# A change to a kernel

A Trainium2 kernel in raw Bass. Each change is traced through the code before it is run; then its result is given, and at the end why.

## The inputs

From the reference program:

~~~python
D_MODEL = 1024
BATCH = 1
SEQ = 1024
DEPTH = 1
PLE_DIM = 256
D_POOL = D_MODEL // 2
POOL_WINDOWS = (2, 4, 8, 16)
N_POOL_GROUPS = len(POOL_WINDOWS)
POOL_GROUP_DIM = D_POOL // N_POOL_GROUPS
SB_HEADS = 8
SB_HEAD_DIM = 64
D_SB = SB_HEADS * SB_HEAD_DIM
Q_BLOCK = 128
D_FF = ((8 * D_MODEL // 3 + 255) // 256) * 256
D_IN = D_POOL + 3 * D_SB + 2 * D_MODEL
RMS_EPS = 1e-6
ML_H = 4
ML_HD = D_MODEL // 8
ML_W = ML_H * ML_HD
ML_CONV = 4
ML_CHUNK = 64
ATT_H = 8
ATT_KV = 2
ATT_HD = 64
ATT_W = ATT_H * ATT_HD
WINDOW = 128
ATT_BLOCK = WINDOW
ROPE_THETA = 10000.0
MIX_W = ML_W + ATT_W
IN_COLS = 4 * ML_W + 2 * ML_H + ATT_W + 2 * ATT_KV * ATT_HD
D_FF_2 = 2816
FFN_CONV = 3
N_MOD = 6
_drawn_inputs = setup_inputs
def setup_inputs(seed=0):
    out = dict(first_inputs(seed))
    for name, value in second_inputs(seed + 1).items():
        if name != "x":
            out[name + "_2"] = value
    return out
def setup_inputs(seed=0):
    import zlib
    import numpy as np
    out = dict(_drawn_inputs(seed))
    spreads = {}
    factors = {'norm_mix': 4.479,
     'pool_scale': 6.354,
     'norm_ffn': 4.471,
     'norm_ple': 200.0,
     'norm_final': 2.759,
     'pre_mix_g_2': 3.991,
     'ml_conv_b_2': 64.0,
     'ml_i_b_2': 200.0,
     'ml_norm_g_2': 24.983,
     'attn_sinks_2': 51.912,
     'attn_norm_g_2': 15.416,
     'post_mix_g_2': 10.343,
     'pre_ffn_g_2': 2.919,
     'ffn_conv_b_2': 7.697,
     'post_ffn_g_2': 11.192}
    for name, (base, spread) in spreads.items():
        noise = np.random.default_rng([zlib.crc32(name.encode()), seed]).standard_normal(out[name].shape)
        drawn = base * np.exp(spread * noise) if base else spread * noise
        out[name] = __import__('jax').numpy.asarray(drawn.astype(out[name].dtype))
    for name, factor in factors.items():
        out[name] = (out[name] * factor).astype(out[name].dtype)
    return out
~~~

## The kernel

This version passes the check below. Parts that the changes do not touch are left out, as marked.

~~~python
from contextlib import ExitStack
import numpy as np
import concourse.bass as bass
from concourse import mybir
F32 = mybir.dt.float32
F32R = mybir.dt.float32r
BF16 = mybir.dt.bfloat16
ACT = mybir.ActivationFunctionType
ALU = mybir.AluOpType
AX = mybir.AxisListType
P = 128
T = 1024
# ... lines 13 to 15 left out
HALF = 512
NH = T // HALF
# ... lines 18 to 33 left out
    at = 0
# ... lines 35 to 58 left out
    half = AT_DIM // 2
# ... lines 60 to 75 left out
SHARED = {name: place for place, names in {
    "sigmoids": ("fail", "beta"),
# ... lines 78 to 107 left out
        self.at = {}
# ... lines 109 to 114 left out
    def of(self, name, key, by=1):
        place, sem = self.sem(name)
        self.value[place] += by
        assert (name, key) not in self.at, (name, key)
        self.at[name, key] = self.value[place]
        return sem, by
# ... lines 121 to 123 left out
    def wait_ge(self, name, key):
        place, sem = self.signals.sem(name)
        known = self.signals.known
        value = known[name, key] if known else 1
        if self.past.get(place, 0) < value:
            self.past[place] = value
            self.engine.wait_ge(sem, value)
    def own(self, name):
        place, sem = self.signals.sem(name)
        value = self.signals.value[place]
        if self.past.get(place, 0) < value:
            self.past[place] = value
            self.engine.wait_ge(sem, value)
class Pairs:
    def __init__(self, mem):
        self.mem, self.n, self.place, self.emptied = mem, 0, {}, [()] * 4
    def take(self, use, emptied):
# ... lines 141 to 143 left out
        before, self.emptied[i] = self.emptied[i], emptied
        return before
# ... lines 146 to 206 left out
    for kind, at in FF_ORDER:
# ... lines 208 to 225 left out
    for at in range(PLAIN):
        units.append(("w_gate2", io["w_up_b"][at]))
        units.append(("w_up2", io["w_up_b"][KF + at]))
    for kind, at in FF_ORDER[PLAIN:]:
# ... lines 230 to 236 left out
def mixing_chunks():
    chunks = []
    for j in range(4):
        for g, par, before in ((1, 0, False), (1, 0, True), (1, 1, False), (1, 1, True), (0, 0, False), (0, 1, False)):
            for n in range(4 * g, 4 * g + 4):
                chunks.append((j, par, g, before, n, 0, 4) if before else (j, par, g, before, n, 4 * g, n - 4 * g + 1))
    return chunks
CHUNKS = mixing_chunks()
PER_PAIR = len(CHUNKS) // 4
QUADS = [CHUNKS[i][:4] for i in range(0, len(CHUNKS), 4)]
SUMS = [(j, par, g) for j, par, g, before in QUADS if g == 0 or before]
def chunk_where(fits):
    return max(i for i, (j, par, g, before, _, first, _) in enumerate(CHUNKS) if fits(j, par, g, first // 4))
def quad_where(fits):
    return max(q for q, (j, par, g, _) in enumerate(QUADS) if fits(j, par, g))
# ... lines 252 to 254 left out
def two_blocks(nc, io, known=None):
    with ExitStack() as ctx:
        S = Signals(nc, ctx, known)
# ... lines 258 to 262 left out
                   "b": {entry: back_first + 2 * at for at, entry in enumerate(FF_ORDER)}}
        lead = {"a": ff_first % 2, "b": back_first % 2}
        def sb_in(scope, name, shape, dt=F32):
            return scope.enter_context(nc.sbuf_tensor(name, shape, dt))
        def sb(name, shape, dt=F32):
            return sb_in(ctx, name, shape, dt)
        consts = sb("consts", [P, N_CONST])
        vecs = sb("vecs", [P, N_VEC])
        ident_bf = sb("ident_bf", [P, P], BF16)
        causal_bf = sb("causal_bf", [P, P], BF16)
        mod = sb("mod", [P, 6 * KD])
        gain = sb("gain", [P, 4 * KD])
        final_gain = sb("final_gain", [P, 4, KD])
        eps_col = sb("eps_col", [P, 2])
        w_raw = sb("w_raw", [P, 2, 1024])
        w_hi = sb("w_hi", [P, 2, 1024], F32R)
        w_lo = sb("w_lo", [P, 2, 1024], F32R)
        tmp = sb("tmp_mem", [P, 2, T])
        norm_row = sb("norm_row", [P, T])
        h_hi = sb("h_hi", [P, KD, T], F32R)
        h_lo = sb("h_lo", [P, KD, T], F32R)
        psum = ctx.enter_context(nc.psum_tensor("psum_mem", [P, 8, HALF], F32))
        pairs = Pairs(psum)
        first = ExitStack()
        x_first = sb_in(first, "x_first", [P, KD, T])
        masks = sb_in(first, "masks", [P, P])
        first.close()
        outer = ExitStack()
        raw = ExitStack()
        yb_raw = sb_in(raw, "yb_raw", [P, 4, T])
# ... lines 293 to 305 stand in the diff
        raw.close()
        ya_lo = sb_in(outer, "ya_lo", [P, 4, T], F32R)
        yb_hi = sb_in(outer, "yb_hi", [P, 4, T], F32R)
        yb_lo = sb_in(outer, "yb_lo", [P, 4, T], F32R)
        ya_hi = sb_in(outer, "ya_hi", [P, 4, T], F32R)
        PAD = 16
        pool_scope = ExitStack()
        u_mem = [sb_in(pool_scope, f"u_mem{i}", [P, T + 128])[:, 0:PAD + T] for i in range(3)]
        pl_hi = [sb_in(pool_scope, f"pl_hi{i}", [P, T], F32R) for i in range(2)]
        pl_lo = [sb_in(pool_scope, f"pl_lo{i}", [P, T], F32R) for i in range(2)]
        pool_scope.close()
        merged = sb_in(outer, "merged", [P, KD, T])
        ada_raw = [sb_in(outer, f"ada_raw{i}", [P, HALF]) for i in range(2)] + [merged[:, KD - 1, HALF:T]]
        ada_sum = [sb_in(outer, f"ada_sum{i}", [P, HALF]) for i in range(2)]
        c_silu = sb_in(outer, "c_silu", [P, KD])
        outer.close()
        resident = ExitStack()
        x1 = sb_in(resident, "x_block1", [P, KD, T])
        ff1 = ExitStack()
        form_hi_mem = sb_in(ff1, "form_hi", [P, 3, KH, HALF], F32R)
        form_lo_mem = sb_in(ff1, "form_lo", [P, 3, KH, HALF], F32R)
        with ExitStack() as forms:
            form_raw = sb_in(forms, "form_raw", [P, 8, HALF])
        hid_hi_a = sb_in(ff1, "hid_hi_a", [P, FFN_GROUP, T], F32R)
        hid_lo_a = sb_in(ff1, "hid_lo_a", [P, FFN_GROUP, T], F32R)
        w_sums = sb_in(ff1, "w_sums", [P, 2, HALF])
        parts = sb_in(ff1, "parts", [P, 2, HALF])
        ff1.close()
        ple = ExitStack()
        p_hi = sb_in(ple, "p_hi", [P, 2, T], F32R)
# ... lines 336 to 355 left out
        CHUNK_ROWS = slice(64, 96)
# ... lines 357 to 364 left out
        at = ExitStack()
# ... lines 366 to 372 left out
        HG = AT_H // AT_KV
# ... lines 374 to 416 left out
        with ExitStack() as raws:
            sb_in(raws, "before_back_raw", [P, 3, KH, HALF])
            back_raw = sb_in(raws, "back_raw", [P, 3, KH, HALF])
        back_hi_mem = sb_in(ys, "back_form_hi", [P, 3, KH, HALF], F32R)
        back_lo_mem = sb_in(ys, "back_form_lo", [P, 3, KH, HALF], F32R)
        hid_hi_b = sb_in(ys, "hid_hi_b", [P, FFN_GROUP, T], F32R)
        hid_lo_b = sb_in(ys, "hid_lo_b", [P, FFN_GROUP, T], F32R)
        back_sums = sb_in(ys, "back_w_sums", [P, 2, HALF])
# ... lines 425 to 436 left out
        def const(name, n=P, rows=P):
            return consts[0:rows, CONST[name]:CONST[name] + n]
        def vec(name, i=0, n=1):
            return vecs[:, VEC[name] + i:VEC[name] + i + n]
        def half_of(n):
            return slice(n * HALF, (n + 1) * HALF)
        def head_rows(par):
            return slice(64 * par, 64 * par + 64)
        def block_of(b):
            return slice(b * P, (b + 1) * P)
        def bank(b):
            return psum[:, b, :]
        carried = {i for i, (_, _, g, before, _, _, _) in enumerate(CHUNKS) if g == 1 and not before}
# ... lines 450 to 462 left out
        def form_hi(j, k, of="a"):
# ... lines 464 to 468 left out
        def form_lo(j, k, of="a"):
# ... lines 470 to 474 left out
        def two_rows(q, late=0):
            return slice(KH * late + 2 * q, KH * late + 2 * q + 2)
# ... lines 477 to 480 left out
        def w_slot(mem, slot, of="a"):
            return mem[:, (slot // 2) ^ lead[of], half_of(slot % 2)]
        def w_source(j, of="a"):
# ... lines 484 to 504 left out
        at_end = {
            "first": [("inv", ("a", 1, "square")), ("inv_v", ("a", 1)), ("sum", ("a", 1)), ("row_v", ("a", 5))],
            "attn": [("y", len(SUMS) - 1), ("weight_lo", LAST), ("mixed", len(QUADS) - 1)],
        }
        def tensor(e):
# ... lines 510 to 521 left out
            def project(use, n, rhs, emptied, blocks=range(KD), beside=0, row_read=None):
# ... lines 523 to 526 left out
                for at, b in enumerate(blocks):
                    high, low = w_hi[:, i, block_of(b)], w_lo[:, i, block_of(b)]
                    x_high, x_low, events = rhs[at]
                    x_event, low_event = events
                    for part, (wt, x) in enumerate(((high, x_high), (high, x_low), (low, x_high))):
                        w.wait_ge(*(low_event if part == 1 else x_event))
                        w.wait_ge("w_lo" if part == 2 else "w_hi", n)
# ... lines 534 to 543 left out
            def one(name, use, rhs, emptied, blocks=range(KD), row_read=None):
                for _ in project(use, take(name), rhs, emptied, blocks, row_read=row_read):
# ... lines 546 to 555 left out
            def sum_partitions(stage, row, emptied, event=None, beside=0):
                use = ("sum", stage)
                for before in pairs.take(use, emptied):
                    w.wait_ge(*before)
# ... lines 560 to 565 left out
            def halved(use, n, half, rhs, blocks=range(KD)):
                i, cols = n % 2, half_of(half)
                for at, b in enumerate(blocks):
                    high, low = w_hi[:, i, block_of(b)], w_lo[:, i, block_of(b)]
                    x_high, x_low, events = rhs(at, half)
                    x_event, low_event = events
                    for part, (wt, x) in enumerate(((high, x_high), (high, x_low), (low, x_high))):
                        w.wait_ge(*(low_event if part == 1 else x_event))
                        w.wait_ge("w_lo" if part == 2 else "w_hi", n)
# ... lines 575 to 585 left out
            def turn(out, in_, rows=P):
                ident = consts[0:rows, CONST["ident"]:CONST["ident"] + rows]
# ... lines 588 to 595 left out
            def turn_values(j, half):
# ... lines 597 to 600 left out
                for b in range(4):
                    made = turn(bank(6 + half)[:, block_of(b)], v_raw[:, block_of(b)])
                made.then_inc(*S.of("v_turned", (j, half)))
            def qkv_steps(j):
                for part in range(3):
                    n = take("w_qkv")
                    i = n % 2
                    for half in range(NH):
# ... lines 609 to 614 left out
                        for k in range(KD):
                            high, low = w_hi[:, i, block_of(k)], w_lo[:, i, block_of(k)]
                            e.matmul(out, high, h_hi[:, k, cols], start=k == 0, stop=False, skip_group_check=True)
                            e.matmul(out, high, h_lo[:, k, cols], start=False, stop=False, skip_group_check=True)
                            w.wait_ge("w_lo", n)
# ... lines 620 to 627 left out
                            yield
                            turn_values(j, half)
            def pool_steps():
                for g in range(2):
                    n = take("w_u")
                    i = n % 2
                    for half in range(NH):
                        out, cols = bank(6 + half), half_of(half)
                        if g == 0:
                            w.wait_ge("v_lo", (3, half, 1))
                        else:
                            w.wait_ge("u_raw", half)
                        w.wait_ge("w_hi", n)
                        for k in range(KD):
                            high, low = w_hi[:, i, block_of(k)], w_lo[:, i, block_of(k)]
                            e.matmul(out, high, h_hi[:, k, cols], start=k == 0, stop=False, skip_group_check=True)
                            e.matmul(out, high, h_lo[:, k, cols], start=False, stop=False, skip_group_check=True)
                            w.wait_ge("w_lo", n)
                            made = e.matmul(out, low, h_hi[:, k, cols], start=False, stop=k == KD - 1,
                                            skip_group_check=True)
                            if k == KD - 1:
                                made.then_inc(*S.of("u_full", (g, half)))
                                if half == NH - 1:
                                    unit_end[n] = ("u_full", (g, half))
                            yield
                            yield
            def score(i):
                j, par, g, before, n, first, blocks = CHUNKS[i]
                z = bank(i % 2)[:, 0:blocks * P]
                if i >= 2:
# ... lines 658 to 672 stand in the diff
                    made = e.matmul(z[:, (blocks - 1) * P:], ident_bf[:, :], causal_bf[:, :], start=False, stop=True,
                                    skip_group_check=True)
                made.then_inc(*S.of("z", i))
            def turn_weights(i):
                blocks = CHUNKS[i][6]
                w.wait_ge("weight", i)
                if i >= 2:
                    w.wait_ge("weight_lo", i - 2)
                for b in range(blocks):
                    made = turn(bank(2 + i % 2)[:, block_of(b)], beta[i % 4][:, block_of(b)])
                made.then_inc(*S.of("weight_turned", i))
            def mix(q, b):
                j, par, g, before = QUADS[q]
                o, c0 = sum_of(q), 0 if before else b * P
                out, v = bank(4 + o % 2)[:, c0:HALF], v_parts[j % 2][:, (0 if before else 4 * g) + b, par, :]
                begins, ends = b == 0 and not (g == 1 and before), b == 3 and not (g == 1 and not before)
                for half in range(NH):
                    w.wait_ge("v_lo", (j, half, 1))
                w.wait_ge("weight_hi", 4 * q + 3)
                if begins:
                    if o >= 2:
                        w.wait_ge("y", o - 2)
                    else:
                        w.wait_ge("inv_m", ("a", 1))
                e.matmul(out, v, weight_hi[q % 2][:, b, c0:HALF], start=begins, stop=False, skip_group_check=True)
                w.wait_ge("weight_lo", 4 * q + 3)
                made = e.matmul(out, v, weight_lo[q % 2][:, b, c0:HALF], start=False, stop=ends, skip_group_check=True)
                if b == 3:
                    made.then_inc(*S.of("mixed", q))
            for half in (1, 0):
# ... lines 703 to 731 left out
            def modulation(q):
# ... lines 733 to 736 left out
                for j in range(KH):
                    made = e.matmul(pairs.whole(use)[:, j:j + 1], ada_sum[q % 2][:, block_of(j)], const("ones", 1),
# ... lines 739 to 775 left out
            def product(i, j, blocks=range(KH), of="a"):
# ... lines 777 to 784 left out
                for k in blocks:
                    high, low = (w_slot(mem, slot, of)[:, block_of(k)] for mem in (w_hi, w_lo))
                    for part, (wt, x) in enumerate(((high, form_hi(j, k, of)), (high, form_lo(j, k, of)),
# ... lines 788 to 792 left out
                        w.wait_ge("w_lo" if part == 2 else "w_hi", (PAIR_OF[of], i, j))
                        made = e.matmul(out, wt, x, start=j <= DIFF_3 and k == 0 and part == 0,
                                        stop=k == KH - 1 and part == 2, skip_group_check=True)
                if blocks[-1] == KH - 1:
# ... lines 797 to 813 left out
            def down(g, of="a"):
                high_mem, high_end = (hid_hi_a, hid_hi_last) if of == "a" else (hid_hi_b, hid_hi_end)
                low_mem, low_end = (hid_lo_a, hid_lo_last) if of == "a" else (hid_lo_b, hid_lo_end)
                for m in range(KD):
# ... lines 818 to 821 left out
                    for i in range(FFN_GROUP):
                        n = g * FFN_GROUP + i
                        high, low = (w_slot(mem, slot, of)[:, block_of(m % 2 * FFN_GROUP + i)] for mem in (w_hi, w_lo))
                        x_high = hidden_first(high_mem, high_end, n)
                        x_low = hidden_first(low_mem, low_end, n)
                        for part, (wt, x) in enumerate(((high, x_high), (high, x_low), (low, x_high))):
                            w.wait_ge("hid_lo" if part == 1 else "hid_hi", (of, n))
                            w.wait_ge("w_lo" if part == 2 else "w_hi", (SLOTS_OF[of], g, slot))
# ... lines 830 to 951 left out
            for b in range(NB):
                made = turn(pairs.whole(use)[:, block_of(b)], tmp[:, 1, block_of(b)])
            made.then_inc(*S.of("full", use))
            turns, to_turn = [], []
            def beside_steps():
                emptied = [("v_at", 0), ("v_at", 0)]
                for s in BESIDE:
                    n = take("w_gates" if s == GATES else "w_ml")
                    i = n % 2
                    for step in range(KD):
# ... lines 962 to 965 left out
                        for k in (k0, k0 + 1):
                            high, low, cols = w_hi[:, i, block_of(k)], w_lo[:, i, block_of(k)], half_of(half)
# ... lines 968 to 971 left out
                            w.wait_ge("w_lo", n)
# ... lines 973 to 981 left out
            def turn_values():
                if to_turn:
# ... lines 984 to 987 left out
                    for b in range(4):
                        made = turn(bank(5)[:, block_of(b)], tmp[:, s % 2, block_of(4 * half + b)])
                    made.then_inc(*S.of("vg_turned", (s, half)))
                    turns.append(("vg_out", (s, half)))
            def attend_scores(n, g):
                first = P if n == 0 else 0
                k0, width = (n - 1) * P + first, 2 * P - first
# ... lines 995 to 999 left out
                for i in range(HG // 2):
                    cols = slice(i * 2 * P, i * 2 * P + width)
                    for b in range(2):
                        h, rows = g * HG + 2 * i + b, head_rows(b)
                        w.wait_ge("q_at", h // 2)
                        w.wait_ge("k_both", (g, b))
                        e.matmul(bank(b)[:, cols], q_at[h // 2][rows, block_of(n)], k_both[g][rows, k0:k0 + width],
# ... lines 1007 to 1012 left out
            def attend_mix(n, g, filler):
                first = P if n == 0 else 0
                k0, width = (n - 1) * P + first, 2 * P - first
                kbs = range(width // P)
                for hp in range(HG // 2):
# ... lines 1018 to 1023 left out
                    for hh in range(2):
                        w.wait_ge("prob", (n, g, 2 * hp + hh))
                        for kb in kbs:
                            made = turn(bank(b)[:, hh * 2 * P + kb * P:hh * 2 * P + (kb + 1) * P],
                                        prob[g][2 * hp + hh][:, block_of(kb)])
# ... lines 1029 to 1044 left out
            def attend_out(n):
# ... lines 1046 to 1049 left out
                for j in range(4):
                    made = turn(bank(5)[:, block_of(j)], o_tok[n % 2][:, block_of(j)])
# ... lines 1052 to 1093 left out
            def chunk_scores(c):
# ... lines 1095 to 1098 left out
                for h in range(ML_H):
                    w.wait_ge("qk_ml", h)
                    w.wait_ge("qk_ml", 4 + h)
                    made = e.matmul(bank(0)[:, block_of(h)], k_ml[h][:, block_of(c)], q_ml[h][:, block_of(c)],
# ... lines 1103 to 1110 left out
                for h in range(ML_H):
                    made = turn(bank(5)[:, block_of(h)], k_ml[h][:, block_of(c)])
# ... lines 1113 to 1145 left out
            def chunk_out(c):
# ... lines 1147 to 1154 left out
                for h in range(ML_H):
                    made = turn(bank(5)[:, block_of(h)], h_norm[c % 2][:, h, :])
# ... lines 1157 to 1268 left out
            for half in range(NH):
                for m in range(KD):
# ... lines 1271 to 1275 left out
                    for k in range(FFN_GROUP):
                        x_high, x_low = hid_hi_end[:, k, :], hid_lo_end[:, k, :]
                        high, low = (w_slot(mem, slot, "b")[:, block_of(m % 2 * FFN_GROUP + k)] for mem in (w_hi, w_lo))
                        for part, (wt, x) in enumerate(((high, x_high), (high, x_low), (low, x_high))):
                            w.wait_ge("hid_lo" if part == 1 else "hid_hi", ("b", HID_LAST + k))
                            w.wait_ge("w_lo" if part == 2 else "w_hi", ("down2", N_GROUPS - 1, slot))
# ... lines 1282 to 1291 left out
        def scalar(e):
            w = Await(S, e)
            taken, done = [0], [0]
            def ahead(n):
                while done[0] < min(taken[0] + n, len(units)):
                    c = done[0]
                    done[0] += 1
                    i, width = c % 2, unit_width[c]
# ... lines 1300 to 1302 left out
                    e.copy(w_hi[:, i, 0:width], w_raw[:, i, 0:width]).then_inc(*S.of("w_hi", c))
# ... lines 1304 to 1345 left out
            def cut_q(j, half, par):
                rows, cols = head_rows(par), half_of(half)
                w.wait_ge("raw", (j, 0, half))
                if j > 0:
                    w.wait_ge("z", chunk_where(lambda j2, par2, g, keys: (j2, par2, g) == (j - 1, par, half)))
                e.copy(q_both[par][rows, cols], tmp[rows, 0, cols]).then_inc(*S.of("q_hi", (j, half, par)))
            def cut_k(j, half, par):
                rows, cols = head_rows(par), half_of(half)
                w.wait_ge("raw", (j, 1, half))
                if j > 0:
                    w.wait_ge("z", chunk_where(lambda j2, par2, g, keys: (j2, par2, keys) == (j - 1, par, half)))
                e.copy(k_twice[par][rows, cols], tmp[rows, 1, cols]).then_inc(*S.of("k_hi", (j, half, par)))
                e.copy(k_twice[par][head_rows(1 - par), cols],
                       tmp[rows, 1, cols]).then_inc(*S.of("k_twice", (j, half, par)))
            def take_values(j, half):
# ... lines 1361 to 1363 left out
                keys = bank(6 + half).rearrange("p (b h d) -> p b h d", b=4, h=2)
                for par in range(2):
                    e.copy(v_parts[j % 2][:, 4 * half:4 * half + 4, par, head_rows(par)],
                           keys[:, :, par, :]).then_inc(*S.of("v_hi", (j, half, par)))
# ... lines 1368 to 1370 left out
                    for half in range(NH):
                        for k in range(KD):
                            yield
                        if part == 2:
                            yield
                            take_values(j, half)
            def pool_steps():
                for g in range(2):
                    unit()
                    for half in range(NH):
                        for k in range(KD):
                            yield
                            yield
                        if g == 0:
                            w.wait_ge("u_full", (g, half))
                            w.wait_ge("q_lo", (3, 0, 1))
                            e.copy(tmp[:, 0, half_of(half)], bank(6 + half)).then_inc(*S.of("u_raw", half))
            for par in range(2):
                cut_q(0, 1, par)
                cut_k(0, 1, par)
            for half in (1, 0):
                take_values(0, half)
            filler = iter(())
            for i in range(len(CHUNKS) + MIX_AFTER + 5):
                j, step = divmod(i, PER_PAIR)
                if step == 0 and j < 4:
                    for _ in filler:
                        pass
                    filler = qkv_steps(j + 1) if j < 3 else pool_steps()
                if i < len(CHUNKS):
# ... lines 1401 to 1409 stand in the diff
                    e.activation(beta[i % 4][:, 0:width], z, ACT.Sigmoid, bias=0.0,
                                 scale=1.0).then_inc(*S.of("beta", i))
                next(filler, None)
                if 0 <= i - 2 < len(CHUNKS):
                    t = i - 2
                    n, blocks, q = CHUNKS[t][4], CHUNKS[t][6], t // 4
                    w.wait_ge("weight_turned", t)
                    if q >= 2:
                        w.wait_ge("mixed", q - 2)
                    e.copy(weight_hi[q % 2][:, 0:blocks, block_of(n % 4)],
                           bank(2 + t % 2)[:, 0:blocks * P].rearrange("p (b t) -> p b t", t=P)
                           ).then_inc(*S.of("weight_hi", t))
                if i in carried:
                    n, first = CHUNKS[i][4], HALF - CHUNKS[i][6] * P
                    w.wait_ge("left", i)
                    e.copy(carry[:, n % 4:n % 4 + 1], left[i % 3][:, first:first + 1]).then_inc(*S.of("carry", i))
                q, b = divmod(i - 4 - MIX_AFTER, 4)
                if b == 3 and q >= 0 and QUADS[q][:3] in SUMS and (QUADS[q][2] == 0 or QUADS[q][3]):
                    o = sum_of(q)
                    j2, par, g = SUMS[o]
                    rows, cols = head_rows(par), half_of(g)
                    w.wait_ge("mixed", q)
                    e.copy(yb_raw[rows, j2, cols],
                           bank(4 + o % 2)[head_rows(1 - par), :]).then_inc(*S.of("y_part", o))
                next(filler, None)
                if j < 3 and step in (16, 17):
                    cut_q(j + 1, 1, step - 16)
                elif j < 3 and step in (18, 19):
                    cut_k(j + 1, 1, step - 18)
                elif j < 4 and step in (0, 1):
# ... lines 1440 to 1444 left out
            for event in at_end["attn"]:
# ... lines 1446 to 1482 left out
            for m in range(KD):
# ... lines 1484 to 1486 left out
                for b, name in enumerate(("g_a", "g_b")):
# ... lines 1488 to 1491 left out
                    e.activation(g, g, ACT.Sigmoid, bias=0.0, scale=1.0).then_inc(*S.of("g_sig", (m, b)))
# ... lines 1493 to 1665 left out
            for m in range(6):
# ... lines 1667 to 1689 left out
                e.activation(s, s, ACT.Sigmoid, bias=0.0, scale=1.0).then_inc(*S.of("pg_sig", m))
# ... lines 1691 to 1708 left out
            def gate_row(m, half):
                s = tmp[:, (3 * m - 1) % 2, half_of(half)]
                w.wait_ge("pg", (m, half))
                e.activation(s, s, ACT.Sigmoid, bias=0.0, scale=1.0).then_inc(*S.of("pg_sig", (m, half)))
# ... lines 1713 to 1773 left out
            def gate_steps():
                f = slice(32, 36)
# ... lines 1776 to 1793 left out
            def beside_out(s, half):
                b, cols = bank(6 + half), half_of(half)
                w.wait_ge("vg", (s, half))
                if s < 8:
                    e.copy(qk[:, s, CP + half * HALF:CP + (half + 1) * HALF], b).then_inc(*S.of("vg_out", (s, half)))
# ... lines 1799 to 1834 left out
            def attend_scores(n, g):
                first = P if n == 0 else 0
                width = 2 * P - first
                hs = slice(g * HG, (g + 1) * HG)
# ... lines 1839 to 1842 left out
                for hh in range(HG):
# ... lines 1844 to 1846 left out
                    e.activation(prob[g][hh][:, 0:width], bank(hh % 2)[:, off:off + width], ACT.Exp,
                                 bias=neg_max[:, hh:hh + 1], scale=at_scale,
                                 accum_out=row_sum[:, hh:hh + 1]).then_inc(*S.of("prob", (n, g, hh)))
            def attend_mix(n, g, filler):
                width = P if n == 0 else 2 * P
# ... lines 1852 to 1856 left out
                i3, o3 = (a.rearrange("p (a c) -> p a c", a=2)[:, :, 0:width] for a in (bank(3), prob_t[1][:, :]))
# ... lines 1858 to 1934 left out
            def chunk_out(c):
                if c >= EARLY:
                    w.wait_ge("h_gated", (c, ML_H - 1))
                    w.wait_ge("vg", (15, 1))
                    e.copy(h_hi[:, 0:ML_H, block_of(c)], h_norm[c % 2][:, :, :]).then_inc(*S.of("h_hi", ("ml", c)))
# ... lines 1940 to 1950 left out
            for c in range(NB):
# ... lines 1952 to 1970 left out
                if c in OPENED:
                    w.own("vg_out")
                    for h in range(ML_H):
                        if OPENED[h] == c:
                            e.activation(sig_o[h][:, :], sig_o[h][:, :], ACT.Sigmoid, bias=0.0,
# ... lines 1976 to 1991 left out
            def out_row(m, half=None):
                whole = half is None
                cols = slice(0, T) if whole else half_of(half)
# ... lines 1995 to 2199 left out
        def vector(e):
# ... lines 2201 to 2231 left out
                low_of_scaled("a", k, x_first, "norm_mix")
                if k >= 1:
                    add_square("a", k, norm_row[:, :], tmp[:, (k - 1) % 2, :])
            w.wait_ge("in_masks", 0)
            e.tensor_copy(causal_bf[:, :], masks[:, :]).then_inc(*S.of("mask", "causal"))
            w.wait_ge("in_const", 0)
            e.tensor_copy(ident_bf[:, :], const("ident")).then_inc(*S.of("mask", "ident"))
            inverse("a", norm_row, tmp[:, 1, :])
            for event in at_end["first"]:
                w.wait_ge(*event)
            def take_raw(j, part, half, src):
                cols = half_of(half)
                if j > 0:
                    for par in range(2):
                        w.wait_ge(("q_hi", "k_hi")[part], (j - 1, half, par))
                        w.own(("q_lo", "k_lo")[part])
                        if part == 1:
                            w.wait_ge("k_twice", (j - 1, half, par))
                w.own("inv_v")
                e.scalar_tensor_tensor(out=tmp[:, part, cols], in0=src, scalar=(SB_DIM ** -0.5, 1.0)[part],
                                       in1=norm_row[:, cols], op0=ALU.mult,
                                       op1=ALU.mult).then_inc(*S.of("raw", (j, part, half)))
            def cut_q(j, half, par):
                rows, other, cols = head_rows(par), head_rows(1 - par), half_of(half)
                w.wait_ge("q_hi", (j, half, par))
                e.tensor_tensor(q_both[par][other, cols], tmp[rows, 0, cols], q_both[par][rows, cols].bitcast(F32),
                                ALU.subtract).then_inc(*S.of("q_lo", (j, half, par)))
            def cut_k(j, half, par):
                rows, cols = head_rows(par), half_of(half)
                w.own("raw")
# ... lines 2262 to 2268 stand in the diff
                    w.wait_ge("v_turned", (0, 1))
                elif j > 0:
                    w.wait_ge("v_turned", (j, 0) if half else (j - 1, 0 if j == 1 else 1))
                e.tensor_tensor(v_raw[:, :], src, norm_row[:, half_of(half)],
                                ALU.mult).then_inc(*S.of("v_raw", (j, half)))
            def take_values(j, half):
                keys = bank(6 + half).rearrange("p (b h d) -> p b h d", b=4, h=2)
                for par in range(2):
                    out = v_parts[j % 2][:, 4 * half:4 * half + 4, par, :]
                    w.wait_ge("v_hi", (j, half, 1))
                    e.tensor_tensor(out[:, :, head_rows(1 - par)], keys[:, :, par, :],
                                    out[:, :, head_rows(par)].bitcast(F32),
                                    ALU.subtract).then_inc(*S.of("v_lo", (j, half, par)))
            def qkv_steps(j):
                for part in range(3):
                    for half in range(NH):
                        for k in range(KD):
                            yield
                        w.wait_ge("qkv", (j, part, half))
                        if part < 2:
                            take_raw(j, part, half, bank(6 + half))
                        else:
                            values(j, half, bank(6 + half))
                            yield
                            take_values(j, half)
            def pool_steps():
                for _ in range(4 * KD):
                    yield
                    yield
            w.wait_ge("full", ("qkv", 1))
            for half in (1, 0):
                take_raw(0, 0, half, pairs.half(("qkv", 0), half))
                take_raw(0, 1, half, pairs.half(("qkv", 1), half))
            for par in range(2):
                cut_q(0, 1, par)
                cut_k(0, 1, par)
            w.wait_ge("full", ("qkv", 2))
            for half in (1, 0):
# ... lines 2307 to 2315 stand in the diff
                    for _ in filler:
                        pass
                    filler = qkv_steps(j + 1) if j < 3 else pool_steps()
                if i < len(CHUNKS):
# ... lines 2320 to 2333 stand in the diff
                next(filler, None)
                if 0 <= i - 2 < len(CHUNKS):
                    t = i - 2
                    n, blocks, q = CHUNKS[t][4], CHUNKS[t][6], t // 4
                    hi = weight_hi[q % 2][:, 0:blocks, block_of(n % 4)]
                    w.wait_ge("weight_hi", t)
                    if q >= 2:
                        w.wait_ge("mixed", q - 2)
                    e.tensor_tensor(weight_lo[q % 2][:, 0:blocks, block_of(n % 4)],
                                    bank(2 + t % 2)[:, 0:blocks * P].rearrange("p (b t) -> p b t", t=P),
                                    hi.bitcast(F32), ALU.subtract).then_inc(*S.of("weight_lo", t))
                q, b = divmod(i - 4 - MIX_AFTER, 4)
                if b == 3 and q >= 0 and (QUADS[q][2] == 0 or QUADS[q][3]):
                    o = sum_of(q)
                    j2, par, g = SUMS[o]
                    rows, cols = head_rows(par), half_of(g)
                    y_rows = yb_raw[rows, j2, cols]
                    w.wait_ge("y_part", o)
                    e.tensor_tensor(y_rows, y_rows, bank(4 + o % 2)[rows, :], ALU.add).then_inc(*S.of("y", o))
                next(filler, None)
                if j < 3 and step in (16, 17):
                    cut_q(j + 1, 1, step - 16)
                elif j < 3 and step in (18, 19):
                    cut_k(j + 1, 1, step - 18)
                elif j < 4 and step in (0, 1):
                    cut_k(j, 0, step)
                elif j < 4 and step in (2, 3):
                    cut_q(j, 0, step - 2)
            for event in at_end["attn"]:
                w.wait_ge(*event)
            for u in u_mem:
# ... lines 2365 to 2374 left out
            for g, window in enumerate(WINDOWS):
# ... lines 2376 to 2385 left out
                src, dst, width = u, a, 1
                w.own("u_zero")
                w.own("u")
                while width < window:
                    e.tensor_tensor(dst[:, PAD:], src[:, PAD:], src[:, PAD - width:PAD - width + T],
                                    ALU.add).then_inc(*S.of("u_sum", (g, width)))
                    w.own("u_sum")
                    src, dst, width = dst, (b if dst is a else a), 2 * width
# ... lines 2394 to 2439 left out
            def take_modulation(q):
                cols = slice(q * KH, (q + 1) * KH)
# ... lines 2442 to 2485 left out
            def weight_low_sum(i, of="a"):
                first = i == (0 if of == "a" else PLAIN)
                if not first:
                    w.wait_ge("w_lo", (PAIR_OF[of], i - 1, SUM_1))
# ... lines 2490 to 2498 left out
                if not first:
                    w.wait_ge("w_lo", (PAIR_OF[of], i - 1, SUM_2))
# ... lines 2501 to 2504 left out
            def weight_high_sum(i, of="a"):
                w.wait_ge("w_lo", (PAIR_OF[of], i, UP_HIGH))
# ... lines 2507 to 2767 left out
            def rotate(s):
# ... lines 2769 to 2781 left out
                if s == 4:
                    w.own("q_at")
                    for g in range(AT_KV):
                        for par in range(2):
                            e.tensor_copy(k_both[g][head_rows(par), :],
                                          tmp[head_rows(g), 0, :]).then_inc(*S.of("k_both", (g, par)))
# ... lines 2788 to 2795 left out
            def attend_scores(n, g):
                first = P if n == 0 else 0
                width = 2 * P - first
                hs = slice(g * HG, (g + 1) * HG)
# ... lines 2800 to 2802 left out
                for b in range(HG // 2):
                    w.wait_ge("at_z", (n, g, b))
                    s3 = bank(b).rearrange("p (a c) -> p a c", a=2)[:, :, 0:width]
# ... lines 2806 to 2814 left out
            def attend_mix(n, g):
                width = P if n == 0 else 2 * P
# ... lines 2817 to 2819 left out
                i3, o3 = (a.rearrange("p (a c) -> p a c", a=2)[:, :, 0:width] for a in (bank(2), prob_t[0][:, :]))
# ... lines 2821 to 2838 left out
            def attend_out(n):
# ... lines 2840 to 2842 left out
                for j in range(4):
                    made = e.tensor_scalar(o_out[n % 2][:, j, :], bank(5)[:, block_of(j)], vec("attn_norm_g", j), None,
# ... lines 2845 to 2870 left out
            def gate_steps():
                f = slice(32, 36)
# ... lines 2873 to 3017 left out
            def chunk_out(c):
                w.wait_ge("h_turned", c)
                for h in range(ML_H):
                    if c >= GATED_FROM[h]:
                        w.wait_ge("sig_o", h)
                        e.scalar_tensor_tensor(out=h_norm[c % 2][:, h, :] if c >= EARLY else q_ml[h][:, block_of(c)],
                                               in0=bank(5)[:, block_of(h)], scalar=vec("ml_norm_g", h),
                                               in1=sig_o[h][:, block_of(c)], op0=ALU.mult,
# ... lines 3026 to 3146 left out
            def late_rows(q):
                rows, cols = two_rows(q, 1), half_of(1)
# ... lines 3149 to 3151 left out
                e.tensor_tensor(y[:, rows, cols], h_hi[:, rows, cols].bitcast(F32), h_lo[:, rows, cols].bitcast(F32),
                                ALU.add).then_inc(*S.of("form", ("b", "late", q)))
            def back_form_one(q):
                rows = two_rows(q)
                w.wait_ge("form_g", ("b", "rows", 1, q))
                w.wait_ge("form_g", ("b", DIFF_3, q))
                e.tensor_tensor(y[:, rows, half_of(0)], y[:, rows, half_of(1)], y[:, rows, half_of(0)],
# ... lines 3159 to 3264 left out
                    end_add(half, m)
                    if half == 1 and m == 5:
                        end_inverse(0)
            for half, k in left_out[:3]:
                end_out(half, k)
            end_inverse(1)
            for half, k in left_out[3:]:
                end_out(half, k)
        def gpsimd(e):
            w = Await(S, e)
            taken, done = [0], [0]
            def ahead(n):
                while done[0] < min(taken[0] + n, len(units)):
                    c = done[0]
                    done[0] += 1
                    i, width = c % 2, unit_width[c]
                    w.wait_ge("w_hi", c)
                    if c >= 2:
                        w.wait_ge(*unit_end[c - 2])
                    e.tensor_tensor(w_lo[:, i, 0:width], w_raw[:, i, 0:width], w_hi[:, i, 0:width].bitcast(F32),
                                    ALU.subtract).then_inc(*S.of("w_lo", c))
            def unit():
                taken[0] += 1
                ahead(1)
            def add_square(stage, k, row, t):
                w.wait_ge("square", (stage, k))
                w.wait_ge(*(("square", (stage, 0)) if k == 1 else added(stage, k - 1)))
                e.tensor_tensor(row, row, t, ALU.add).then_inc(*S.of("row_g", (stage, k)))
            ahead(2)
            taken[0] = 2
# ... lines 3295 to 3300 stand in the diff
                    unit()
                    for half in range(NH):
                        for k in range(KD):
                            yield
                        if part == 2:
                            yield
            def pool_steps():
                for g in range(2):
                    unit()
                    for _ in range(2 * KD):
                        yield
                        yield
            filler = iter(())
            for i in range(len(CHUNKS)):
                j, step = divmod(i, PER_PAIR)
                if step == 0 and j < 4:
                    for _ in filler:
                        pass
                    filler = qkv_steps(j + 1) if j < 3 else pool_steps()
                next(filler, None)
                width = CHUNKS[i][6] * P
                kept = beta[i % 4][:, 0:width]
                w.wait_ge("left", i)
                w.wait_ge("beta", i)
                e.tensor_tensor(kept, kept, left[i % 3][:, HALF + 1 - width:HALF + 1],
                                ALU.mult).then_inc(*S.of("weight", i))
                next(filler, None)
            for _ in filler:
                pass
            for event in at_end["attn"]:
# ... lines 3331 to 3356 left out
            def fill(key, slot, source, of):
                w.wait_ge("w_hi", key)
                e.tensor_tensor(w_slot(w_lo, slot, of), source, w_slot(w_hi, slot, of).bitcast(F32),
                                ALU.subtract).then_inc(*S.of("w_lo", key))
# ... lines 3361 to 3475 left out
            def chunk_out(c):
                w.wait_ge("h_hi", ("ml", c))
                e.tensor_tensor(h_lo[:, 0:ML_H, block_of(c)], h_norm[c % 2][:, :, :],
                                h_hi[:, 0:ML_H, block_of(c)].bitcast(F32),
# ... lines 3480 to 3522 left out
            def rows_sum(late, half, q):
                rows, cols = two_rows(q, late), half_of(half)
                w.wait_ge("sum", ("mid", 1))
                w.wait_ge("h_lo", ("ffn2", KH * late + 2 * q + 1, half))
                e.tensor_tensor(y[:, rows, cols], h_hi[:, rows, cols].bitcast(F32), h_lo[:, rows, cols].bitcast(F32),
                                ALU.add).then_inc(*S.of("form_g", ("b", "rows", half, q) if late == 0 else ("b", "late", q)))
# ... lines 3529 to 3593 left out
        def sync(e):
            w = Await(S, e)
            taken, done = [0], [0]
            def ahead(n):
                while done[0] < min(taken[0] + n, len(units)):
                    c = done[0]
                    done[0] += 1
                    if c >= 2:
                        w.wait_ge("w_hi", c - 2)
                        w.wait_ge("w_lo", c - 2)
# ... lines 3604 to 3642 left out
            def raw_emptied(n):
                if n < 2:
                    w.wait_ge("w_hi", ff_first - 2 + n)
                    w.wait_ge("w_lo", ff_first - 2 + n)
                    return
                kind, at = FF_ORDER[n // 2 - 1]
                if kind == "down":
                    for slot in (2 * (n % 2), 2 * (n % 2) + 1):
                        w.wait_ge("w_lo", ("down", at, slot))
                elif n % 2 == 0:
                    w.wait_ge("w_lo", ("gu", at, DIFF_4))
                else:
                    w.wait_ge("w_lo", ("gu", at, DIFF_3))
                    w.wait_ge("w_lo", ("gu", at, GATE_HIGH))
# ... lines 3657 to 3758 left out
            def park_attention(n):
                w.wait_ge("o_out", n)
                e.dma_start(io["o_park"].rearrange("j p t -> p j t")[:, :, block_of(n)],
# ... lines 3762 to 3832 left out
            def back_emptied(at, row):
                if at == PLAIN:
                    w.wait_ge("w_lo", back_first + 2 + row)
                    return
                kind, n = FF_ORDER[at - 1]
                if kind == "down":
                    for slot in (2 * row, 2 * row + 1):
                        w.wait_ge("w_lo", ("down2", n, slot))
                elif row == 0:
                    w.wait_ge("w_lo", ("gu2", n, DIFF_4))
                else:
                    w.wait_ge("w_lo", ("gu2", n, DIFF_3))
                    w.wait_ge("w_lo", ("gu2", n, GATE_HIGH))
# ... lines 3846 to 3867 left out
def stripes(w, first=0, last=None, k=KD, m=1):
# ... lines 3869 to 3874 left out
def layout(a):
# ... lines 3876 to 3900 left out
    def put(name, value, rows=P):
        vecs[0:rows, VEC[name]:VEC[name] + value.shape[1]] = value
# ... lines 3903 to 3934 left out
~~~

## The check

Each version is built for the chip and then run in the instruction-level simulator with its race detector on. The run must end, and the outputs must be finite and agree with the reference within bounds. A version can fail by a data race, a semaphore race, a deadlock, NaN or inf, wrong values, a read of memory that it has not written, or a refusal by the build. The simulator fills memory that was never written with NaN and refuses most reads of bytes that still belong to an earlier tile.

## Change 1, to the kernel above

~~~diff
--- before.py
+++ after.py
@@ -293,13 +293,12 @@
         attn = ExitStack()
         q_both = [sb_in(attn, f"q_both{par}", [P, T], F32R) for par in range(2)]
         k_twice = [sb_in(attn, f"k_twice{par}", [P, T], F32R) for par in range(2)]
-        k_low = sb_in(attn, "k_low", [P, T], F32R)
+        k_low = [sb_in(attn, f"k_low{par}", [P, T], F32R) for par in range(2)]
         v_parts = [sb_in(attn, f"v_parts{i}", [P, NB, 2, P], F32R) for i in range(2)]
         v_raw = sb_in(attn, "v_raw", [P, HALF])
         weight_hi = [sb_in(attn, f"weight_hi{i}", [P, 4, HALF], F32R) for i in range(2)]
         weight_lo = [sb_in(attn, f"weight_lo{i}", [P, 4, HALF], F32R) for i in range(2)]
         beta = [sb_in(attn, f"beta{i}", [P, HALF]) for i in range(4)]
-        fail = [sb_in(attn, f"fail{i}", [P, HALF + 1]) for i in range(2)]
         left = [sb_in(attn, f"left{i}", [P, HALF + 1]) for i in range(3)]
         carry = sb_in(attn, "carry", [P, 4])
         attn.close()
@@ -658,15 +657,16 @@
                     w.wait_ge("beta", i - 2)
                 else:
                     w.wait_ge("raw", (0, 1, 0))
-                half, keys, rows = first // 4, slice(first * P, (first + blocks) * P), head_rows(par)
+                half, keys = first // 4, slice(first * P, (first + blocks) * P)
                 w.wait_ge("q_hi", (j, g, par))
                 w.wait_ge("q_lo", (j, g, par))
                 w.wait_ge("k_hi", (j, half, par))
                 w.wait_ge("k_twice", (j, half, par))
                 e.matmul(z, q_both[par][:, block_of(n)], k_twice[par][:, keys], start=True, stop=False,
                          skip_group_check=True)
+                w.wait_ge("k_zero", par)
                 w.wait_ge("k_lo", (j, half, par))
-                made = e.matmul(z, q_both[par][rows, block_of(n)], k_low[rows, keys], start=False, stop=before,
+                made = e.matmul(z, q_both[par][:, block_of(n)], k_low[par][:, keys], start=False, stop=before,
                                 skip_group_check=True)
                 if not before:
                     w.wait_ge("mask", "causal")
@@ -1401,9 +1401,11 @@
                     width = CHUNKS[i][6] * P
                     z = bank(i % 2)[:, 0:width]
                     w.wait_ge("z", i)
-                    if i >= 2:
-                        w.wait_ge("left", i - 2)
-                    e.activation(fail[i % 2][:, HALF - width:HALF], z, ACT.Sigmoid, bias=0.0,
+                    if i >= 3:
+                        w.wait_ge("weight", i - 3)
+                        if (i - 3) in carried:
+                            w.own("carry")
+                    e.activation(left[i % 3][:, HALF - width:HALF], z, ACT.Sigmoid, bias=0.0,
                                  scale=-1.0).then_inc(*S.of("fail", i))
                     if i >= 4:
                         w.wait_ge("weight_turned", i - 4)
@@ -2262,7 +2264,7 @@
                 if j > 0:
                     w.wait_ge("z", chunk_where(lambda j2, par2, g, keys: (j2, par2, keys) == (j - 1, par, half)))
                 w.wait_ge("k_hi", (j, half, par))
-                e.tensor_tensor(k_low[rows, cols], tmp[rows, 1, cols], k_twice[par][rows, cols].bitcast(F32),
+                e.tensor_tensor(k_low[par][rows, cols], tmp[rows, 1, cols], k_twice[par][rows, cols].bitcast(F32),
                                 ALU.subtract).then_inc(*S.of("k_lo", (j, half, par)))
             def values(j, half, src):
                 if j == 0 and half == 0:
@@ -2307,9 +2309,6 @@
                 values(0, half, pairs.half(("qkv", 2), half))
                 take_values(0, half)
             filler = iter(())
-            for i in range(2):
-                e.memset(fail[i][:, HALF:HALF + 1], 1.0).then_inc(*S.of("fail_one", i))
-            w.own("fail_one")
             for i in range(len(CHUNKS) + MIX_AFTER + 5):
                 j, step = divmod(i, PER_PAIR)
                 if step == 0 and j < 4:
@@ -2320,14 +2319,12 @@
                     before, n, width = CHUNKS[i][3], CHUNKS[i][4], CHUNKS[i][6] * P
                     first = HALF - width
                     w.wait_ge("fail", i)
-                    if i >= 3:
-                        w.wait_ge("weight", i - 3)
-                        if (i - 3) in carried:
-                            w.wait_ge("carry", i - 3)
                     if before:
                         w.wait_ge("carry", i - 4)
+                    e.memset(left[i % 3][:, HALF:HALF + 1], 1.0).then_inc(*S.of("fail_one", i))
+                    w.own("fail_one")
                     at = first if i in carried else first + 1
-                    after = fail[i % 2][:, at:HALF + 1][:, ::-1]
+                    after = left[i % 3][:, at:HALF + 1][:, ::-1]
                     e.tensor_tensor_scan(left[i % 3][:, at:HALF + 1][:, ::-1], after, after,
                                          carry[:, n % 4:n % 4 + 1] if before else 1.0, ALU.mult,
                                          ALU.min).then_inc(*S.of("left", i))
@@ -3295,6 +3292,8 @@
             ahead(1)
             for event in at_end["first"]:
                 w.wait_ge(*event)
+            for par in range(2):
+                e.memset(k_low[par][head_rows(1 - par), :], 0.0).then_inc(*S.of("k_zero", par))
             unit()
             def qkv_steps(j):
                 for part in range(3):
~~~

### Trace

1. The hunks, in order.
 - Allocation: `k_low` becomes two [P, T] F32R tensors, and both `fail` buffers go.
 - Tensor `score`: the low product uses all 128 rows of `q_both[par]` and `k_low[par]`, with a wait on `k_zero`.
 - Scalar: the sigmoid at scale -1 writes `left[i % 3]`. The wait on `left` i-2 becomes `weight` i-3, plus `own("carry")`.
 - Vector `cut_k`: writes `k_low[par]`.
 - Vector prologue: the two memsets go.
 - Vector loop: waits on `weight` i-3 and `carry` i-3 go. A per-chunk memset of column 512 with `own("fail_one")` arrives, and the scan works in place.
 - GpSimd: zeroes the other 64 rows of each `k_low`.

2. Space, bytes per partition, from the start of `outer`.
 - Old: yb_raw 16384, q_both to 24576, k_twice to 32768, k_low to 36864, v_parts to 53248, v_raw to 55296, weight_hi to 71680, weight_lo to 88064, beta to 96256, fail to 100360, left to 106516.
 - New: k_low to 40960, v_parts to 57344, v_raw to 59392, weight_hi to 75776, weight_lo to 92160, beta to 100352, left to 106508.
 - Padding aside, the scope shrinks by 8 bytes, so space does not refuse it.

3. Do the shifted buffers meet the first phase? `x_first` holds 0..32768 and `masks` 32768..33280. `k_low[0]` begins at 32768, so the GpSimd memset of rows 64..127 lands on `masks`. Vector reads `masks` in `e.tensor_copy(causal_bf[:, :], masks[:, :])`, after `in_masks`. That copy precedes `inverse("a", ...)` on the same queue. GpSimd first waits for all of `at_end["first"]`, including `("inv_v", ("a", 1))`. The Trainium skill's PSUM page states that the VectorE queue is strict FIFO and that engine-attached updates fire on completion. `inv_v` would follow the copy if Vector signals it inside `inverse`; that body is left out. Its name, and Vector's `w.own("inv_v")` in `take_raw`, support that reading. `k_low[1]`, 36864..40960, lies above `masks`.

4. Do they meet the next phase? `merged` spans 65536..98304, `ada_raw` 98304..102400, and `ada_sum` runs to 106496. `ada_raw[0]` formerly overlaid `fail`, and now overlays `beta[3]`. The last reader of beta is the tensor turn, and `("weight_lo", LAST)` follows that turn through `weight_turned` and `weight_hi`. The last readers of left are weight multiplies before those turns. The `at_end["attn"]` list therefore covers both. The sync lines that load `ada_raw` are left out.

5. Is the new matmul right? Rows `head_rows(par)` of `q_both[par]` hold the high part of q, and the other rows hold the low part from `cut_q`. In `k_low[par]` the head rows hold the low part of k, and the others hold 0. The sum is q_hi·k_lo + q_lo·0, the old product. Both q halves are waited for with `q_hi` and `q_lo`. The zeros are waited for with `w.wait_ge("k_zero", par)`, values 1 and 2. Contraction over 128 partitions is legal, and both operands start at partition 0. The removed local `rows` has no other use in the printed body.

6. Can anything overwrite the zeros? For par 0 Vector writes rows 0..63 and GpSimd rows 64..127; for par 1 this is reversed. Reloads for j > 0 touch only head rows, and wait for `z` of the last chunk of (j-1, par, half). The zeros last through all four j.

7. Is the GpSimd memset legal? It targets SBUF, starts at partition 64 or 0, is 4-byte aligned and writes an F32R view. The Trainium skill does not say whether memset accepts float32r, and no printed memset has that type. Zero is exact in any rounding. This remains a build risk, as does one more semaphore name against the semaphore limit, whose count is in omitted lines.

8. Loop by hand, i = 0. CHUNKS[0] is (0, 0, 1, False, 4, 4, 1): width 128, first 384. Scalar writes left[0] columns 384..511. Vector waits for `fail` 0, memsets column 512, and waits for its own increment. Chunk 0 is carried, so at = 384 and the scan reads 512 down to 384. Every column read has been written. GpSimd reads 385..512; scalar's carry reads 384 after `left` 0. For an uncarried chunk at = first + 1; column first keeps a sigmoid that no later line reads. With width 512, first = 0 and the sigmoid covers 0..511.

9. Does the in-place scan damage itself? Input and output are the identical reversed pattern `[:, at:HALF + 1][:, ::-1]`. Each step reads its element before writing that same position, and the running value is carried internally. The partial-overlap hazard on the VectorE page concerns shifted copies in a two-port mode, which is not this form. The recurrence min(fail·state, fail) is unchanged, starting from 1.0 or the carry column.

10. Reuse at i = 3, slot 0. Scalar waits for `weight` 0, whose GpSimd instruction waited for `left` 0. Scan 0 and multiply 0 are therefore complete. Chunk 0 is carried, and `own("carry")` waits for every carry scalar has issued, including 0, 1 and 2. Each of those needs only an earlier `left`. At i = 50 the slot is 2: `weight` 47 guards it, and 47 mod 24 = 23 is a g = 0 chunk, so no carry is owed. At i = 95, slot 2, `weight` 92 does the same.

11. Vector lost its own waits. The memset at i overwrites column 512, which multiply i-3 read and scan i-3 wrote. It waits for `fail` i, whose activation issued after scalar passed `weight` i-3. The chain is complete, and carries the carry read too. The `carry` i-4 wait for `before` chunks remains. A carry column is rewritten only after `left` i, behind every earlier scan that read it.

12. Scalar lost the wait on `left` i-2. Did it guard anything besides `fail[i % 2]`? The z bank is guarded by tensor's wait on `beta` i-2, and beta slots by `weight_turned` i-4. Nothing printed is exposed.

13. Can the earlier demand on `weight` i-3 close a cycle? That multiply needs `left` and `beta` i-3 and GpSimd's filler up to step i-3. The filler needs scalar's `w_hi` from steps no later than i-3, and tensor's `unit_end` from earlier steps, where score needs at most beta two chunks back. All lie before scalar's step i. At the drains, i = 24, 48, 72, each engine drains before its chunk work, so nothing points forward.

14. `fail_one` now takes keys 0..95, each once, so the assertion in `of` holds. `own` waits for the current value, which Vector has already issued if no other engine shares the name. The members of SHARED are left out beyond `sigmoids`.

15. No fault was found. The riskiest new access is scalar's write into `left[i % 3]`, closed by `w.wait_ge("weight", i - 3)` with `w.own("carry")`. The remaining doubt is the float32r memset and the semaphore budget. The forecast is that the version passes.

Verdict before the run: it passes the check (chance of passing: 80 in 100).

### Result

The version was refused by the build.

~~~text
AssertionError: memset: ap has dtype dt.float32r, which MEMSET cannot write (the compiler back end fails NEFF generation with NCC_IXCG864, an ISA check); memset a float32 bitcast of the access pattern instead, ap.bitcast(dt.float32), which fills it with the constant's float32 bits (a float32r matmul truncates the low 12 mantissa bits of whatever the tile holds)
  line 3929, in kernel: known = build(bacc.Bacc("TRN2", target_bir_lowering=False, num_devices=1), arrays)
  line 3924, in build: return two_blocks(nc, io, known)
  line 3864, in two_blocks: block.gpsimd(gpsimd)
  line 3296, in gpsimd: e.memset(k_low[par][head_rows(1 - par), :], 0.0).then_inc(*S.of("k_zero", par))
~~~

## Trying a fix

Step 7 named this risk. The message rejects MEMSET to `dt.float32r` at line 3296, the new GpSimd zeroing of `k_low[par]`. A repair must write the same zero bits through a float32 view. The other new memset targets `left`, already F32, so no other printed line needs mending.

~~~diff
--- before.py
+++ after.py
@@ -3294,5 +3294,5 @@
                 w.wait_ge(*event)
             for par in range(2):
-                e.memset(k_low[par][head_rows(1 - par), :], 0.0).then_inc(*S.of("k_zero", par))
+                e.memset(k_low[par][head_rows(1 - par), :].bitcast(F32), 0.0).then_inc(*S.of("k_zero", par))
             unit()
             def qkv_steps(j):
~~~

The bitcast changes only the type of the destination: the same 64 rows receive zero bits, which lose nothing when the float32r matmul truncates them. Space, counts and waits are unchanged. The refusal may still have hidden a semaphore limit, or a race where `k_low[0]` overlays `masks`, if `inv_v` does not follow the copy of `masks`. The in-place scan and its waits hold in the printed lines, so passing is likely. Chance of passing: 85 in 100.

The patched version failed with a data race.

~~~text
RaceCondition: Serialization hazard (Pool instruction with Q7 core 4 writing SBUF partitions 64-79 then Pool instruction with Q7 core 0 writing SBUF partitions 64-79): the earlier instruction is Pool instruction #8 and engine Pool is only synchronized with Pool instructions through #7 when the current instruction issues; two Q7 cores both reading, or both writing, the same 16 SBUF partitions at the same time can corrupt data and hang the Pool engine (seen on trn2 hardware). Make the Pool engine wait for the earlier instruction's completion before it issues the current one.
Earlier instruction:
I-22466 :  PL TensorTensor wait:S[s_full]>=1 out=[dt.float32r@w_lo_set:[[2048, 128], [1, 1024]]] in=[dt.float32@w_raw_set:[[2048, 128], [1, 1024]], dt.float32@w_hi_set:[[2048, 128], [1, 1024]]] op=AluOpType.subtract  update:S[s_w_lo]++1
Current instruction:
[cut]
~~~

### A second try, on top of the first

The float32r refusal is gone; the run shows a race that it hid. Pool cores are counted from the operand's start partition. The earlier instruction, the `w_lo` subtract waiting for `s_full`, starts at 0, so core 4 writes partitions 64-79. The current one is cut, but fits the memset for par 0, which starts at 64, so core 0 writes them. The waits in `at_end["first"]` do not cover that subtract, issued by `ahead(1)`. The mirror case follows: `unit()` issues another 128-partition subtract behind the memset with no wait on `k_zero`. A repair needs GpSimd to wait for its last `w_lo` before the memsets, and for both `k_zero` increments after them. The two memsets share no partitions. Zeroing from partition 0 instead would overwrite rows that Vector fills.

~~~diff
--- before.py
+++ after.py
@@ -3293,6 +3293,8 @@
             for event in at_end["first"]:
                 w.wait_ge(*event)
+            w.wait_ge("w_lo", done[0] - 1)
             for par in range(2):
                 e.memset(k_low[par][head_rows(1 - par), :].bitcast(F32), 0.0).then_inc(*S.of("k_zero", par))
+            w.wait_ge("k_zero", 1)
             unit()
             def qkv_steps(j):
~~~

After `ahead(2)` and `ahead(1)`, `done[0] - 1` is 2, the newest subtract, so nothing of Pool is in flight at the first memset. The `k_zero` wait closes the other side before `unit()`. Both waits name instructions already issued on the same queue, so neither adds a cycle. What remains is a fault further on: `masks` under `k_low[0]`, the reuse of `left`, or the moved buffers under left-out loads. These weigh little. Chance of passing: 86 in 100.

The patched version passed the check.

The run confirms both parts together: the bitcast and the two GpSimd waits close the faults in the simulator; the patched version was not run on a chip. It cures them. It gives up the overlap of the memsets with the subtracts on either side. Neither wait was tested alone, and no run showed the mirror case. By core placement, the next subtract needs only par 0's zeros: par 1's memset starts at partition 0, as that subtract does. Vector could zero the rows instead. The second try dismissed zeroing from partition 0 too quickly: zeroing each whole tile from there overwrites nothing that Vector fills if `cut_k` waits for it. Neither form was run.

## Why change 1 failed

The first fault is decided by the builder's own rule, given in its message: MEMSET does not write float32r; the message offers a float32 bitcast of the pattern instead. Before the change the printed memsets wrote `fail`, which had the default `F32`.

The second fault is one of core placement. The Trainium skill's GPSIMD page states that consecutive Pool instructions are not a barrier between the Q7 cores. The cores are counted from the start partition of the operand, so two instructions that start at different partitions can put two cores on the same 16 partitions, even where their bytes differ. Where both cores read, or both write, a wait on the earlier completion or an explicit drain has to stand between them. Before the change the printed GpSimd neighbours here, the `w_lo` subtracts, all started at partition 0, so each core kept its own partitions.

On a chip. The build refuses this version, so no program exists and nothing reaches a chip.

The trace in hindsight. Step 7 stood at the right line and let it go. It noted "writes an F32R view" and "no printed memset has that type", then offered "Zero is exact in any rounding". That answers a question of value, while legality turns on the output dtype of the instruction. Step 15 still forecast a pass with it as a "remaining doubt". The F32R writers that are printed are copies, `tensor_tensor` and the like, so they do not vouch for MEMSET.

Step 7 also wrote "starts at partition 64 or 0" and asked only whether that start is legal. No step compared it with the GpSimd neighbours, which start at 0. Step 3 leaned on the waits of `at_end["first"]`, but those order Vector's `masks` copy; the second run showed that they leave GpSimd's own subtract uncovered. The patched version adds that wait and one on `k_zero`.

The byte totals of steps 2 and 4 and the slots of step 10 recount correctly.

To carry over. When a change adds a memset, look up the dtype its tile was allocated with: this builder refuses a float32r output and takes a float32 bitcast of it. That the constant is exact does not make the operand legal.
